# Conditioned two-layer network with Fourier mixing, attention, gated recurrences and an MLP

A Trainium2 kernel in raw Bass, and a series of changes to it. Each change is traced through the code, then its result is given.

Each phase runs as numbered weight units: SP loads a unit into Wraw, ACT copies it into Whi, Pool subtracts to make Wlo, and PE multiplies and raises acc_ready. A two-slot ring holds the weights, and two accumulator halves, acc(0) and acc(1) in PSUM banks 0 to 3, hold the products until ACT or DVE evacuates them and raises acc_free. Banks 4 to 7 mainly serve the work beside the units: transposes, norm sums and, in the hg phase, diagonal, level, state and output products; the attention scores take banks 0 to 5. Every engine runs its own program, ordered by counting semaphores whose targets follow from unit, tile, head and level numbers, and PE, ACT and DVE meet at a rendezvous between groups of phases.

## The inputs

The reference program's inputs, by name, type and shape:

~~~text
x: float32 [1, 1024, 1024]
c: float32 [1, 1024]
ctx: float32 [1, 256, 1024]
c_ctx: float32 [1024]
norm_g: float32 [2, 1024]
ada_w: float32 [2, 1024, 3072]
ada_b: float32 [2, 3072]
even_w_in: float32 [1, 1024, 3072]
even_q_norm: float32 [1, 64]
even_k_norm: float32 [1, 64]
even_lambda_q1: float32 [1, 64]
even_lambda_k1: float32 [1, 64]
even_lambda_q2: float32 [1, 64]
even_lambda_k2: float32 [1, 64]
even_subln: float32 [1, 128]
even_w_out: float32 [1, 1024, 1024]
odd_w_in: float32 [1, 1024, 4096]
odd_conv_w: float32 [1, 3, 1024]
odd_w_out: float32 [1, 1024, 1024]
lb_logits_2: float32 [1, 1024]
norm_mix_2: float32 [1, 1024]
w_in_2: float32 [1, 1024, 8192]
conv_w_2: float32 [1, 4, 1024]
conv_b_2: float32 [1, 1024]
w_r_2: float32 [1, 4, 256, 256]
b_r_2: float32 [1, 1024]
w_i_2: float32 [1, 4, 256, 256]
b_i_2: float32 [1, 1024]
lam_2: float32 [1, 1024]
hg_norm_2: float32 [1, 128]
w_out_2: float32 [1, 1024, 1024]
norm_mlp_2: float32 [1, 1024]
w_up_2: float32 [1, 1024, 4096]
w_down_2: float32 [1, 4096, 1024]
norm_final_2: float32 [1024]
~~~

## The kernel

This version passes the check below. Parts that the changes do not touch are left out, as marked.

~~~python
import concourse.bass as bass
from concourse import mybir
import numpy as np
F32 = mybir.dt.float32
F32R = mybir.dt.float32r
I32 = mybir.dt.int32
ALU = mybir.AluOpType
ACT = mybir.ActivationFunctionType
AX = mybir.AxisListType
P = 128
D = 1024
N = 1024
NC = 256
NK = NC + N
KT = D // P
NT = N // P
GRID_W = 64
GROUPS = 4
HEADS = 4
DH = 64
HG_HEADS = 8
LEVELS = 7
EPS = 1e-6
LAM_INIT = 0.8 - 0.6 * float(np.exp(-0.3 * 0))
SCALE = DH ** -0.5
F_MIN = 1e-30
RG_C = 8.0
# ... lines 28 to 33 left out
HALF_ROWS = ("even_q_norm", "even_k_norm")
LAMBDAS = ("even_lambda_q1", "even_lambda_k1", "even_lambda_q2", "even_lambda_k2")
def columns_of(params):
    at, out = 0, {}
    for name, rows in params:
        out[name] = at
        at += rows
    return out, at
COL1, N1 = columns_of(PARAMS1)
COL2, N2 = columns_of(PARAMS2)
PHASES = [("four", 4), ("q", 4), ("k", 4), ("v", 4), ("g", 8), ("eo", 8), ("oi", 32), ("oo", 8),
          ("rg", 32), ("hg", 40), ("ho", 8), ("mlp", 64)]
BASE = {}
# ... lines 47 to 50 left out
UNITS = _at
def shape_tables():
# ... lines 53 to 71 left out
    for lev in range(LEVELS):
        L = 1 << lev
# ... lines 74 to 80 left out
def build(nc, I, out_dram, x_scratch):
    names = {}
    def sem(name):
        if name not in names:
            names[name] = nc.alloc_semaphore(name)
        return names[name]
    base = 16512
    def at(name, offset, shape, dt=F32):
        return nc.alloc_sbuf_tensor_at(name, [P] + list(shape), dt, offset=base + offset)
    KB = 1024
# ... lines 91 to 101 left out
    M = at("M", c0 + 2560, [48, 2])
# ... lines 103 to 108 left out
    ZERO = Dv[:, 24:32]
    LB = Dv[:, 32:40]
    OMLB = Dv[:, 40:48]
    SPL = Dv[:, 48:56]
    EPSC = Dv[:, 56:57]
    NLAM = Dv[:, 57:58]
    SUBG = Dv[:, 58:59]
    NSPL = Dv[:, 64:72]
    y0 = 92 * KB
    x0 = y0 + 32 * KB
    t0 = x0 + 32 * KB
    Y = at("Y", y0, [KT, N])
    X = at("X", x0, [KT, N])
    adaW = at("adaW", y0, [4, KT, 256])
    rows = at("rows", t0, [2, P])
    xs = at("xs", t0 + 1 * KB, [2, D])
    Xc = at("Xc", t0 + 9 * KB, [KT, NC])
    sq = at("sq", t0 + 17 * KB, [2, N])
    Rn = at("Rn", t0 + 25 * KB, [N])
    tn = at("tn", t0 + 1 * KB, [2, N])
    hc0 = t0 + 52992 - 16 * KB
    Hch = at("Hch", hc0, [KT, NC], F32R)
    Hcl = at("Hcl", hc0 + 8 * KB, [KT, NC], F32R)
    AB = at("AB", x0, [NT, GROUPS, 2, P])
# ... lines 133 to 154 left out
    cv = at("cv", t0 + 9 * KB, [N])
    sg = at("sg", t0 + 13 * KB, [N])
    cv2 = at("cv2", t0 + 17 * KB, [N])
    xp = at("xp", t0, [N + 3])
    xc = at("xc", t0 + 5 * KB, [2, N])
    xch = at("xch", t0 + 13 * KB, [2, N], F32R)
    xcl = at("xcl", t0 + 21 * KB, [2, N], F32R)
    gel = at("gel", t0 + 29 * KB, [2, N])
    ra = at("ra", t0 + 37 * KB, [2, N])
    ru = at("ru", t0 + 45 * KB, [N])
    hq = at("hq", t0, [N])
    hk = at("hk", t0 + 4 * KB, [N])
    hF = at("hF", t0 + 8 * KB, [N])
    hR = at("hR", t0 + 12 * KB, [N])
    hZ = at("hZ", t0 + 16 * KB, [2, N])
    hP = at("hP", t0 + 24 * KB, [N])
    hkt = at("hkt", t0 + 28 * KB, [N])
    hvt = at("hvt", t0 + 32 * KB, [N])
    hg = at("hg", t0 + 36 * KB, [N])
    hm = at("hm", t0 + 40 * KB, [N])
    ho = at("ho", t0 + 44 * KB, [N])
    hS = at("hS", t0 + 48 * KB, [P])
    mk = at("mk", t0 + 48 * KB + 512, [LEVELS, 64], I32)
    Uh = at("Uh", y0, [KT, N], F32R)
    Ul = at("Ul", t0, [KT, N], F32R)
    ut = at("ut", t0 + 32 * KB, [2, N])
    sq2 = at("sq2", t0 + 40 * KB, [2, N])
    os_ = at("os_", t0 + 9 * KB, [2, D])
    PS = nc.alloc_psum_tensor("PS", [P, 4096], F32)
    def acc(s):
        return PS[:, s * 1024:(s + 1) * 1024]
    def bank(b, n=512, off=0):
        return PS[:, b * 512 + off:b * 512 + off + n]
    w_loaded = [sem("w_loaded0"), sem("w_loaded1")]
    raw_free = sem("raw_free")
    hi_ready, lo_ready = sem("hi_ready"), sem("lo_ready")
    acc_ready = sem("acc_ready")
    acc_free = [sem("acc_free0"), sem("acc_free1")]
    def got(eng, i, n, b):
        eng.wait_ge(acc_ready, i * n + (b + 3))
    NORM = {"nx": 0, "nc": 1, "n1": 2, "n2": 3, "n3": 4, "n4": 5}
    SPLIT = {"eo": 0, "oo": 1, "ho": 2, "mlp": 3}
    def evacuated(eng, i, n, b):
        eng.wait_ge(acc_free[b % 2], i * (n // 2) + (b // 2 + 2))
    phase_end = sem("phase_end")
    met = {"pe": 0, "act": 0, "dve": 0}
    def rendezvous(name, eng):
        met[name] += 1
        eng.drain().then_inc(phase_end, 1)
        eng.wait_ge(phase_end, 3 * met[name])
    nW = I
    def mat(ap):
        return ap.rearrange("(k p) m -> p k m", p=P)
# ... lines 208 to 216 left out
    def sp_program(sp):
        def unit_from(u, slot, dst, src):
            need = sp.snap(u + 1)
            sp.wait_ge(sem("rows_cleared"), 1)
            sp.wait_ge(lo_ready, need)
            sp.dma_start(dst, src).then_inc(w_loaded[slot], 16)
        def units(phase, n_iter, cols, m):
            n = len(cols)
            with sp.Fori(1, n_iter + 1) as i:
                for j, (off, step) in enumerate(cols):
                    col = sp.snap(i * step + (off - step))
                    unit_from(i * n + (BASE[phase] + j - n), j % 2, Wraw[:, j % 2, :, :], m[:, :, bass.ds(col, P)])
# ... lines 229 to 289 left out
        for t in range(NT):
            sp.wait_ge(sem("os_ready"), t + 1)
            sp.dma_start(orow[:, t, :], os_[:, t % 2, :]).then_inc(sem(f"stored{t % 2}"), 16)
        sp.wait_ge(sem("stored0"), 16 * (NT // 2))
        sp.wait_ge(sem("stored1"), 16 * (NT // 2))
    n_params = sum(2 if n in HALF_ROWS else 1 for n, _ in PARAMS1 + PARAMS2)
    def pool_program(pool):
        def split(u, slot, tiles=KT):
            pool.wait_ge(hi_ready, u + 1)
            pool.tensor_tensor(Wlo[:, slot, 0:tiles, :], Wraw[:, slot, 0:tiles, :],
                               Whi[:, slot, 0:tiles, :].bitcast(F32), ALU.subtract).then_inc(lo_ready, 1)
        def splits(a, b):
            with pool.Fori(0, (b - a) // 2) as i:
                for s in range(2):
                    split(i * 2 + (a + s), (a + s) % 2)
        pool.sem_inc(lo_ready, 2)
        splits(0, BASE["eo"])
        pool.wait_ge(phase_end, 2 * 3)
        pool.memset(qs[:, :, :, :], 0.0)
        pool.drain()
        with pool.Fori(0, 16) as j:
            for s in range(2):
                h, c = pool.snap(j // 4), pool.snap((j % 4) * 256 + s * 128)
                pool.wait_ge(sem("s_psum"), j * 4 + (2 * s + 2))
                for m in range(2):
                    r = slice(64 * m, 64 * m + 64)
                    pool.tensor_copy(qs[r, s, m, :].rearrange("p (a n) -> p a n", a=1), qT[r, bass.ds(h, 1), bass.ds(c, P)]).then_inc(sem("qs_ready"), 1)
                    pool.drain()
        splits(BASE["eo"], BASE["rg"])
        with pool.Fori(0, 4) as i:
            for j in range(8):
                split(i * 8 + (BASE["rg"] + j), j % 2, 4 if j in (4, 5) else KT)
        splits(BASE["hg"], UNITS)
    gate = lambda l: 24 * l + 16
    COPY, IDN, SQRT, SQUARE = ACT.Copy, ACT.Identity, ACT.Sqrt, ACT.Square
    def act_program(act):
        def split(u, slot, load, tiles=KT):
            act.wait_ge(w_loaded[slot], load)
            act.wait_ge(acc_ready, u + 1)
            act.activation(Whi[:, slot, 0:tiles, :], Wraw[:, slot, 0:tiles, :], COPY).then_inc(hi_ready, 1)
        def split_next(i, n, b, tiles=KT):
            b += 1
            if b < UNITS:
                split(i * n + b, b % 2, i * (8 * n) + 16 * (b // 2 + 1), tiles)
        def norm(tag, src, n, tiles_hi, shift, b0, squares=True):
            for k in range(KT if squares else 0):
                act.wait_ge(sem("sq_free"), KT * NORM[tag] + k + 1)
                act.activation(sq[:, k % 2, 0:n], src[:, k, 0:n], SQUARE).then_inc(sem("sq_ready"), 1)
            act.wait_ge(sem("sq_free"), KT * (NORM[tag] + 1) + 2)
            act.activation(Rn[:, 0:n], bank(b0, n), SQRT, bias=EPSC, scale=1.0 / D).then_inc(sem("rms_root"), 1)
            if tiles_hi is None:
                return
            for k in range(KT):
                act.wait_ge(sem("scaled"), KT * NORM[tag] + k + 1)
                act.activation(tiles_hi[:, k, 0:n], tn[:, k % 2, 0:n], IDN, bias=shift(k)).then_inc(sem("norm_hi"), 1)
        def square(i, n, b, k, s, tag):
            evacuated(act, i, n, b)
            act.wait_ge(sem("sq_free"), k + (KT * NORM[tag] + 1))
            act.activation((sq2 if tag == "n4" else sq)[:, s, :], X[:, k, :], SQUARE).then_inc(sem("sq_ready"), 1)
        def split_y(tag):
            for k in range(KT):
                act.activation(Hh[:, k, :], Y[:, k, :], COPY).then_inc(sem("y_hi"), 1)
        act.wait_ge(sem("p1_ready"), 1)
        act.activation(cs[:, :, 0], P1[:, COL1["c"]:COL1["c"] + 8], ACT.Silu).then_inc(sem("cs_ready"), 1)
        act.activation(cs[:, :, 1], P1[:, COL1["c_ctx"]:COL1["c_ctx"] + 8], ACT.Silu).then_inc(sem("cs_ready"), 1)
        act.wait_ge(sem("lb_shifted"), 1)
# ... lines 356 to 401 left out
        with act.Fori(0, 2) as i:
            for s in range(2):
# ... lines 404 to 408 left out
                act.activation(qsq[:, N:NK], bank(6, NC), COPY)
                act.drain().then_inc(acc_free[s], 1)
        act.wait_ge(sem("vfm_free"), 5)
        act.wait_ge(sem("qR_free"), 9)
        with act.Fori(0, 2) as i:
            for s in range(2):
                split_next(i, 2, BASE["g"] + s)
                got(act, i, 2, BASE["g"] + s)
                act.wait_ge(sem("sg_free"), i * 2 + (s + 1))
                act.activation((qsq, qR)[s][:, 0:N], acc(s), ACT.Silu).then_inc(acc_free[s], 1)
        with act.Fori(0, 2) as i:
            for s in range(2):
                split_next(i, 2, BASE["g"] + 4 + s)
                got(act, i, 2, BASE["g"] + 4 + s)
                act.activation(Y[:, i * 2 + (4 + s), :], acc(s), ACT.Silu).then_inc(acc_free[s], 1)
        rendezvous("act", act)
        def exps(i, s, m):
            if m == 0:
                act.wait_ge(sem("o_psum"), i + (s + 1))
            act.wait_ge(sem("negmax"), i * 2 + (2 * s + m + 1))
            act.activation(prob[:, s, m, :], PS[:, 1536 * m:1536 * m + NK], ACT.Exp, bias=acol[:, s, 2 + m:3 + m],
                           scale=SCALE, accum_out=acol[:, s, 4 + m:5 + m]).then_inc(sem("exp_ready"), 1)
        def weights_out(i, s, g):
            n = 4 if g < 2 else 2
            act.wait_ge(sem("pt_psum"), i * 3 + (3 * s + g + 1))
            act.activation(probT[:, s, 4 * g:4 * g + n, :], bank(6 + g % 2, n * P).rearrange("p (t n) -> p t n", n=P),
                           COPY).then_inc(sem("pt_ready"), 1)
        def output_out(i, s):
            act.wait_ge(sem("o_psum"), i + (s + 3))
            act.activation(obig[:, i + s, :], bank(7, P), IDN, scale=acol[:, s, 6:7]).then_inc(sem("o_ready"), 1)
        def tile_pair(i, s, back):
            weights_out(back, 1 - s, 0)
            weights_out(back, 1 - s, 1)
            exps(i, s, 0)
            weights_out(back, 1 - s, 2)
            exps(i, s, 1)
            output_out(back, 1 - s)
        exps(0, 0, 0)
        exps(0, 0, 1)
        with act.Fori(0, 15) as j:
            tile_pair(j * 2, 1, j * 2)
            tile_pair(j * 2 + 2, 0, j * 2)
# ... lines 451 to 454 left out
        act.wait_ge(sem("ossq"), 1)
        act.activation(ocol[:, 32:64], ocol[:, 0:32], SQRT, bias=EPSC, scale=1.0 / (2 * DH)).then_inc(sem("oroot"), 1)
        rendezvous("act", act)
        act.dma_start(X[:, :, :].rearrange("p k n -> p (k n)"), x_scratch).then_inc(sem("x_back"), 16)
# ... lines 459 to 464 left out
        with act.Fori(0, 8) as i:
# ... lines 466 to 468 left out
            act.wait_ge(sem("cgs_free"), i + 1)
            act.activation(cgs[:, :], acc(0), COPY).then_inc(acc_free[0], 1)
            split_next(i, 4, b + 1)
            split_next(i, 4, b + 2)
            got(act, i, 4, b + 2)
            act.wait_ge(sem("osg_free"), i + 1)
            act.activation(sg[:, :], acc(0), ACT.Silu).then_inc(acc_free[0], 1)
            split_next(i, 4, b + 3)
        rendezvous("act", act)
# ... lines 478 to 483 left out
        with act.Fori(0, 4) as i:
            b = BASE["rg"]
            for m in range(2):
                split_next(i, 8, b + m)
                got(act, i, 8, b + m)
                act.wait_ge(sem("xp_free"), i * 2 + (m + 1))
                act.activation(xp[:, 3:3 + N], acc(m), COPY).then_inc(acc_free[m], 1)
                act.wait_ge(sem("xc_ready"), i * 2 + (m + 1))
                act.activation(xch[:, m, :], xc[:, m, :], COPY).then_inc(sem("xch_ready"), 1)
            for m in range(2):
                split_next(i, 8, b + 2 + m, 4 if m == 1 else KT)
                got(act, i, 8, b + 2 + m)
                act.wait_ge(sem("scan_done"), i * 2 + (m + 1))
                act.activation(gel[:, m, :], acc(m), ACT.Gelu_apprx_tanh).then_inc(acc_free[m], 1)
            split_next(i, 8, b + 4, 4)
            got(act, i, 8, b + 4)
            act.activation(ra[:, 1, :], bank(4, N), ACT.Sigmoid, bias=P2[:, bass.ds(i * 2 + (COL2["b_r_2"] + 1), 1)]).then_inc(sem("rg_psum_read"), 1)
            act.activation(ra[:, 0, :], acc(0), ACT.Sigmoid, bias=P2[:, bass.ds(i * 2 + COL2["b_r_2"], 1)]).then_inc(acc_free[0], 1)
            split_next(i, 8, b + 5)
            got(act, i, 8, b + 5)
            act.activation(Y[:, i * 2 + 1, :], bank(6, N), ACT.Sigmoid, bias=P2[:, bass.ds(i * 2 + (COL2["b_i_2"] + 1), 1)]).then_inc(sem("rg_psum_read"), 1)
            act.activation(Y[:, i * 2, :], acc(1), ACT.Sigmoid, bias=P2[:, bass.ds(i * 2 + COL2["b_i_2"], 1)]).then_inc(acc_free[1], 1)
            for m in range(2):
                act.drain()
                act.wait_ge(sem("ru_free"), i * 2 + (m + 1))
                act.activation(ru[:, :], ra[:, m, :], ACT.Tanh, scale=NSPL[:, bass.ds(i * 2 + m, 1)])
                act.drain()
                act.activation(ra[:, m, :], ra[:, m, :], ACT.Exp, scale=SPL[:, bass.ds(i * 2 + m, 1)]).then_inc(sem("a_ready"), 1)
                act.wait_ge(sem("w_ready"), i * 2 + (m + 1))
                act.activation(ru[:, :], xp[:, 3:3 + N], SQRT).then_inc(sem("root_ready"), 1)
            for m in range(2):
                split_next(i, 8, b + 6 + m)
                got(act, i, 8, b + 6 + m)
                act.wait_ge(sem("scan_done"), i * 2 + (2 + m + 1))
                act.activation(ra[:, m, :], acc(m), ACT.Sigmoid).then_inc(acc_free[m], 1)
        act.dma_start(mk[:, :, :].rearrange("p a b -> p (a b)"), nW["masks"]).then_inc(sem("mk_loaded"), 16)
        rendezvous("act", act)
        with act.Fori(0, 4) as i:
            for s in range(2):
                b = BASE["hg"] + 5 * s
                split_next(i, 10, b)
                got(act, i, 10, b)
                act.wait_ge(sem("head_done"), i * 2 + (s + 1))
                act.activation(hq[:, :], acc(b % 2), ACT.Silu).then_inc(acc_free[b % 2], 1)
                split_next(i, 10, b + 1)
                got(act, i, 10, b + 1)
                act.activation(hF[:, :], acc((b + 1) % 2), ACT.Sigmoid)
                act.activation(hk[:, :], acc((b + 1) % 2), ACT.Sigmoid, scale=-1.0).then_inc(acc_free[(b + 1) % 2], 1)
                split_next(i, 10, b + 2)
                got(act, i, 10, b + 2)
                act.activation(ho[:, :], acc(b % 2), COPY).then_inc(acc_free[b % 2], 1)
                act.wait_ge(sem("vt_psum"), i * 2 + (s + 1))
                act.activation(hvt[:, :], bank(6, N), COPY).then_inc(sem("vt_ready"), 1)
                split_next(i, 10, b + 3)
                got(act, i, 10, b + 3)
                act.activation(hg[:, :], acc((b + 1) % 2), ACT.Silu).then_inc(acc_free[(b + 1) % 2], 1)
                split_next(i, 10, b + 4)
                act.wait_ge(sem("kt_psum"), i * 2 + (s + 1))
                act.activation(hkt[:, :], bank(6, N), COPY).then_inc(sem("kt_ready"), 1)
                got(act, i, 10, b + 4)
                act.activation(hm[:, :], acc(b % 2), ACT.Sigmoid).then_inc(acc_free[b % 2], 1)
                act.wait_ge(sem("ho_psum"), i * 2 + (s + 1))
                act.activation(hk[:, :], bank(4, N), SQUARE).then_inc(sem("hosq"), 1)
                act.wait_ge(sem("hossq"), i * 2 + (s + 1))
                act.activation(hF[:, :], bank(6, N), SQRT, bias=EPSC, scale=1.0 / P).then_inc(sem("horoot"), 1)
        rendezvous("act", act)
        split_y("ho")
# ... lines 551 to 555 left out
        def mlp_chunk(c, last):
            for k in range(8):
                split_next(c, 16, BASE["mlp"] + k)
                got(act, c, 16, BASE["mlp"] + k)
                act.wait_ge(sem("ut_free"), c * 8 + (k + 1))
                act.activation(ut[:, k % 2, :], acc(k % 2), ACT.Relu).then_inc(acc_free[k % 2], 1)
                act.wait_ge(sem("usq_ready"), c * 8 + (k + 1))
                act.activation(Uh[:, k, :], sq2[:, k % 2, :], COPY).then_inc(sem("uh_ready"), 1)
# ... lines 564 to 577 left out
    def dve_program(dve):
# ... lines 579 to 594 left out
        def split_y(tag):
            for k in range(KT):
                dve.wait_ge(sem("y_hi"), KT * SPLIT[tag] + k + 1)
                tt(Hl[:, k, :], Y[:, k, :], Hh[:, k, :].bitcast(F32), ALU.subtract).then_inc(sem("y_lo"), 1)
        def residual(tag, layer):
            with dve.Fori(0, 4) as i:
                for s in range(2):
                    got(dve, i, 2, BASE[tag] + s)
                    k = i * 2 + s
                    if layer is None:
                        tt(X[:, k, :], X[:, k, :], acc(s), ALU.add).then_inc(acc_free[s], 1)
                    else:
                        stt(X[:, k, :], acc(s), M[:, i * 2 + (gate(layer) + s), 0:1], X[:, k, :], ALU.mult,
                            ALU.add).then_inc(acc_free[s], 1)
            dve.drain()
# ... lines 610 to 661 left out
        dve.drain()
        ts(OMLB, LB, -1.0, 1.0, ALU.mult, ALU.add)
        ts(SUBG, P1[:, COL1["even_subln"]:COL1["even_subln"] + 1], 1.0 - LAM_INIT, None, ALU.mult)
        with dve.Fori(0, 6) as i:
            for s in range(4):
                dve.wait_ge(sem("ada_psum"), i * 4 + (s + 1))
                k = i * 8 + 2 * s
                bias = P1[:, bass.ds(k + COL1["ada_b"], 2)].rearrange("p (a b) -> p a b", b=1).to_broadcast([P, 2, 2])
                tt(M[:, bass.ds(k, 2), :], bank(4 + s, 4, 256).rearrange("p (a b) -> p a b", b=2), bias, ALU.add).then_inc(sem("m_ready"), 1)
        dve.drain()
        for dst, l, c in ((A0, 0, 0), (A0c, 0, 1), (A1, 1, 0)):
            stt(dst, M[:, 24 * l + 8:24 * l + 16, c], 1.0, P1[:, COL1["norm_g"] + 8 * l:COL1["norm_g"] + 8 * l + 8], ALU.add, ALU.mult)
        dve.wait_ge(sem("lamexp"), 1)
        tt(NLAM, small[:, 9:10], small[:, 8:9], ALU.subtract)
        dve.drain()
        ts(NLAM, NLAM, -LAM_INIT, None, ALU.add)
        dve.drain()
        dve.wait_ge(sem("xt_free"), NT + 2 + 2)
        norm("nx", X, N, Hh, Hl, lambda k: A0[:, k:k + 1], lambda k: M[:, k, 0:1])
        norm("nc", Xc, NC, Hch, Hcl, lambda k: A0c[:, k:k + 1], lambda k: M[:, k, 1:2])
        dve.wait_ge(sem("x_saved"), 16)
        rendezvous("dve", dve)
        with dve.Fori(0, 2) as i:
            for s in range(2):
                dve.wait_ge(sem("chan_psum"), i * 2 + (s + 1))
                dve.tensor_copy(AB[:, :, i * 2 + s, :, :].rearrange("p t a c -> p t (a c)"),
                                bank(4, 2048).rearrange("p (t x) -> p t x", t=NT)).then_inc(sem("ab_ready"), 1)
        for j in range(2):
            dve.wait_ge(sem("fourier_psum"), j + 1)
            dve.tensor_copy(Y[:, 0:4, j * 512:(j + 1) * 512], PS[:, 0:2048].rearrange("p (g n) -> p g n", g=4)).then_inc(sem("fourier_free"), 1)
        dve.wait_ge(sem("rope_loaded"), 16)
        for ph, n, dst, off in (("q", N, qT, 0), ("k", NK, kT, NC)):
            g = P1[:, COL1[f"even_{ph}_norm"]:COL1[f"even_{ph}_norm"] + 1]
            with dve.Fori(0, 2) as i:
                for s in range(2):
                    dve.wait_ge(sem("qroot"), i * 2 + ((0 if ph == "q" else 4) + s + 1))
                    dve.reciprocal(qR[:, 0:n], qR[:, 0:n])
                    dve.drain()
                    stt(qz[:, :], acc(s), g, qR[:, 0:N], ALU.mult, ALU.mult).then_inc(acc_free[s], 1)
                    if ph == "k":
                        stt(kT[:, i * 2 + s, 0:NC], bank(6, NC), g, qR[:, N:NK], ALU.mult, ALU.mult).then_inc(sem("ctx_free"), 1)
# ... lines 703 to 722 left out
        def front(i, s):
            for m in range(2):
                dve.wait_ge(sem("s_psum"), i * 2 + (2 * s + m + 5))
                dve.reduce_max(acol[:, s, m:m + 1], PS[:, 1536 * m:1536 * m + NK], AX.X)
                dve.drain()
                ts(acol[:, s, 2 + m:3 + m], acol[:, s, m:m + 1], -SCALE, None, ALU.mult).then_inc(sem("negmax"), 1)
        def combine(i, s):
            dve.wait_ge(sem("exp_ready"), i * 2 + (2 * s + 2))
            dve.reciprocal(acol[:, s, 6:8], acol[:, s, 4:6])
            dve.drain()
            stt(acol[:, s, 8:9], acol[:, s, 4:5], acol[:, s, 7:8], NLAM, ALU.mult, ALU.mult)
            dve.drain()
            stt(prob[:, s, 0, :], prob[:, s, 1, :], acol[:, s, 8:9], prob[:, s, 0, :], ALU.mult, ALU.add).then_inc(sem("weights_ready"), 1)
        front(0, 0)
        combine(0, 0)
# ... lines 738 to 751 left out
        dve.wait_ge(sem("oroot"), 1)
        dve.reciprocal(ocol[:, 64:96], ocol[:, 32:64])
        dve.drain()
        for b in range(8):
            dve.wait_ge(sem("osc_free"), b + 1)
            tt(osc[:, b % 2, :, :], obig[:, 4 * b:4 * b + 4, :],
               ocol[:, 64 + 4 * b:68 + 4 * b].rearrange("p (a b) -> p a b", b=1).to_broadcast([P, 4, P]), ALU.mult).then_inc(sem("osc_ready"), 1)
            dve.wait_ge(sem("oT_psum"), b + 1)
            yv = Y[:, 4 + b // 2, (b % 2) * 512:(b % 2) * 512 + 512]
            stt(yv, bank(6 + b % 2), SUBG, yv, ALU.mult, ALU.mult).then_inc(sem("oT_free"), 1)
        rendezvous("dve", dve)
        split_y("eo")
        dve.wait_ge(sem("x_back"), 16)
# ... lines 765 to 770 left out
        with dve.Fori(0, 8) as i:
# ... lines 772 to 774 left out
            got(dve, i, 4, b + 1)
            tt(up[:, 1:1 + N], acc(1), cgs[:, :], ALU.mult).then_inc(acc_free[1], 1)
            dve.drain().then_inc(sem("cgs_free"), 1)
            ts(cv[:, :], up[:, 0:N], w[0], None, ALU.mult)
# ... lines 779 to 786 left out
            got(dve, i, 4, b + 3)
            tt(Y[:, i, :], cv2[:, :], acc(1), ALU.mult).then_inc(acc_free[1], 1)
        rendezvous("dve", dve)
        split_y("oo")
# ... lines 791 to 794 left out
        with dve.Fori(0, 4) as i:
# ... lines 796 to 809 left out
            for m in range(2):
# ... lines 811 to 817 left out
                dve.drain()
                stt(tmp, tmp, 1.0, ru[:, :], ALU.add, ALU.mult).then_inc(sem("w_ready"), 1)
                dve.wait_ge(sem("root_ready"), i * 2 + (m + 1))
                tt(yf, yf, ru[:, :], ALU.mult).then_inc(sem("ru_free"), 1)
                dve.drain()
                dve.tensor_tensor_scan(tmp, ra[:, m, :], yf, 0.0, ALU.mult, ALU.add)
                dve.drain()
                tt(yf, tmp, gel[:, m, :], ALU.mult).then_inc(sem("scan_done"), 1)
            dve.drain().then_inc(sem("xp_free"), 1)
            for m in range(2):
                evacuated(dve, i, 8, b + 6 + m)
                tt(Y[:, i * 2 + m, :], Y[:, i * 2 + m, :], ra[:, m, :], ALU.mult)
            dve.drain()
        rendezvous("dve", dve)
        def level_scores(i, s, lev):
            L = 1 << lev
            dve.wait_ge(sem("mk_loaded"), 16)
            dve.wait_ge(sem("level_psum"), i * 14 + (7 * s + lev + 1))
            dve.copy_predicated(hP[:, :].rearrange("p (c b two l) -> p c b two l", c=8, two=2, l=L)[:, :, :, 1, :],
                                mk[:, lev:lev + 1, :].to_broadcast([P, 8, 64]).rearrange("p c (b l) -> p c b l", l=L),
                                bank(4 + lev % 2).rearrange("p (c b l) -> p c b l", c=8, l=L)).then_inc(sem("level_read"), 1)
        dve.wait_ge(sem("mk_loaded"), 16)
        with dve.Fori(0, 4) as i:
            for s in range(2):
                b = BASE["hg"] + 5 * s
                hd = i * 2 + s
                omlb, lb = OMLB[:, bass.ds(hd, 1)], LB[:, bass.ds(hd, 1)]
                dve.memset(hR[:, :], 1.0)
                evacuated(dve, i, 10, b + 1)
                ts(hF[:, :], hF[:, :], omlb, lb, ALU.mult, ALU.add)
                ts(hk[:, :], hk[:, :], omlb, None, ALU.mult).then_inc(sem("hk_ready"), 1)
                dve.drain()
                ts(hF[:, :], hF[:, :], F_MIN, None, ALU.max)
                for lev in range(LEVELS):
                    L = 1 << lev
                    v = lambda x: x.rearrange("p (b two l) -> p b two l", two=2, l=L)
                    F4, R4, Z4 = v(hF[:, :]), v(hR[:, :]), v(hZ[:, lev % 2, :])
                    dve.drain()
                    dve.wait_ge(sem("z_free"), i * 14 + (7 * s + lev + 1))
                    tt(Z4[:, :, 1, :], v(hq[:, :])[:, :, 1, :], F4[:, :, 1, :], ALU.mult)
                    tt(Z4[:, :, 0, :], v(hk[:, :])[:, :, 0, :], R4[:, :, 0, :], ALU.mult).then_inc(sem("z_ready"), 1)
                    dve.drain()
                    nb = N // (2 * L)
                    tt(R4[:, :, 0, :], R4[:, :, 0, :], F4[:, :, 1, L - 1:L].to_broadcast([P, nb, L]), ALU.mult)
                    dve.drain()
                    tt(F4[:, :, 1, :], F4[:, :, 1, :], F4[:, :, 0, L - 1:L].to_broadcast([P, nb, L]), ALU.mult)
                    if lev:
                        level_scores(i, s, lev - 1)
                    else:
                        dve.wait_ge(sem("diag_psum"), hd + 1)
                        tt(hP[:, :].rearrange("p (c t) -> p c t", t=P), bank(4, N).rearrange("p (c t) -> p c t", t=P),
                           identb, ALU.mult).then_inc(sem("diag_read"), 1)
                dve.drain()
                tt(hk[:, :], hk[:, :], hR[:, :], ALU.mult).then_inc(sem("kend_ready"), 1)
                tt(hq[:, :], hq[:, :], hF[:, :], ALU.mult)
                level_scores(i, s, LEVELS - 1)
                dve.drain()
                for c in range(1, 8):
                    dve.wait_ge(sem("kv_psum"), hd + 1)
                    Sc, kv = hR[:, c * P:(c + 1) * P], bank(6, P, (c - 1) * P)
                    if c == 1:
                        dve.tensor_copy(Sc, kv)
# ... lines 880 to 882 left out
                dve.drain().then_inc(sem("states_ready"), 1)
                dve.wait_ge(sem("horoot"), hd + 1)
                dve.reciprocal(hF[:, :], hF[:, :])
                evacuated(dve, i, 10, b + 4)
# ... lines 887 to 914 left out
    def pe_program(pe):
        mm = pe.matmul
        def products(i, n, b, rhs, start=0, kt=KT, first=False):
# ... lines 918 to 930 left out
            last.then_inc(acc_ready, 1)
        def unit(i, n, b, rhs=(Hh, Hl), first=False):
            products(i, n, b, rhs, first=first)
        def norm_sum(tag, n, b0, k, s, start=False, stop=False):
            ring = sq2 if tag == "n4" else sq
            pe.wait_ge(sem("sq_ready"), k + (KT * NORM[tag] + 1))
            for c in range(0, n, 512):
                w = min(512, n - c)
                ins = mm(PS[:, b0 * 512 + c:b0 * 512 + c + w], ones, ring[:, s, c:c + w], start=start, stop=stop)
            ins.then_inc(sem("sq_free"), 1)
        def norm_sums(tag, n, b0):
            for k in range(KT):
                norm_sum(tag, n, b0, k, k % 2, k == 0, k == KT - 1)
        def h_tile(tag):
            return lambda k: pe.wait_ge(sem("norm_lo"), KT * NORM[tag] + k + 1)
# ... lines 946 to 954 left out
        pe.transpose(bank(6, N1), rows[0:N1, 0, :], ident[0:N1, 0:N1])
        pe.transpose(bank(6, N2, 128), rows[0:N2, 1, :], ident[0:N2, 0:N2]).then_inc(sem("p_psum"), 1)
        for t in range(NT + 2):
            pe.wait_ge(sem(f"xs_loaded{t % 2}"), 16 * (t // 2 + 1))
            pe.wait_ge(sem("xt_free"), t + 1)
            for k in range(KT):
                ins = pe.transpose(acc(t % 2)[:, k * P:(k + 1) * P], xs[:, t % 2, k * P:(k + 1) * P], ident)
            ins.then_inc(sem("xt_ready"), 1)
            pe.drain().then_inc(sem("xs_free"), 1)
        pe.wait_ge(sem("cs_ready"), 2)
        with pe.Fori(0, 6) as i:
            for s in range(4):
                pe.wait_ge(sem(f"ada_loaded{s}"), i * 16 + 16)
                pe.wait_ge(sem("m_ready"), i * 4 + (s + 1))
                for m in range(2):
                    for k in range(KT):
                        ins = mm(bank(4 + s, 2, 256 + 2 * m), adaW[:, s, k, m * P:(m + 1) * P], cs[:, k, :], start=(k == 0), stop=(k == KT - 1))
                ins.then_inc(sem("ada_psum"), 1)
                pe.drain().then_inc(sem("ada_free"), 1)
        pe.wait_ge(sem("m_ready"), 24 + 4)
        pe.wait_ge(sem("lamprod"), 1)
        mm(bank(7, 2), ones[0:64, :], small[0:64, 16:18], start=True, stop=True).then_inc(sem("lamsum"), 1)
        norm_sums("nx", N, 4)
        norm_sums("nc", NC, 6)
        rendezvous("pe", pe)
        pe.wait_ge(sem("chan_loaded"), 16)
        def chan_dft(i, s):
            pe.wait_ge(acc_free[s], i * 1 + 2)
            pe.wait_ge(sem("ab_ready"), i * 2 + (s + 1))
            for t in range(NT):
                ins = mm(bank(4 + t // 2, 256, (t % 2) * 256), uf[:, s, t * P:(t + 1) * P], chan[:, :], start=True, stop=True)
            ins.then_inc(sem("chan_psum"), 1)
            pe.drain().then_inc(sem("uf_free"), 1)
# ... lines 988 to 992 left out
        with pe.Fori(0, 2) as j:
            for q in range(16):
                pe.wait_ge(sem(f"piece_loaded{q % 8}"), j * 32 + 16 * (q // 8 + 1))
                if q == 0:
                    pe.wait_ge(sem("fourier_free"), j + 1)
                for g in range(GROUPS):
                    ins = mm(bank(g), AB[:, q // 2, g, q % 2, :], piece[:, q % 8, :], start=(q == 0), stop=(q == 15))
                if q == 15:
                    ins.then_inc(sem("fourier_psum"), 1)
                pe.drain().then_inc(sem("piece_free"), 1)
        pe.wait_ge(sem("fourier_free"), 3)
        for ph in ("q", "k", "v"):
            with pe.Fori(0, 2) as i:
# ... lines 1006 to 1035 left out
        def scores(i, s, m, first=False):
            h = pe.snap(i // 8)
            pe.wait_ge(sem("qs_ready"), i * 2 + (2 * s + 2))
            if not first:
                pe.wait_ge(sem("exp_ready"), i * 2 + (2 * s + m - 1))
            for c in range(0, NK, 512):
                w = min(512, NK - c)
                ins = mm(PS[:, 1536 * m + c:1536 * m + c + w].rearrange("p (a n) -> p a n", a=1), qs[:, s, m, :],
                         kT[:, bass.ds(h, 1), c:c + w], start=True, stop=True)
            ins.then_inc(sem("s_psum"), 1)
        def turn(i, s, g, first=False):
            if g == 0:
                pe.wait_ge(sem("weights_ready"), i + (s + 1))
            if g == 1 and not first:
                pe.wait_ge(sem("o_ready"), i + s)
            elif g == 2 or (g == 0 and not first):
                pe.wait_ge(sem("pt_ready"), i * 3 + (3 * s + g // 2))
            for t in range(4 * g, min(4 * g + 4, 10)):
                ins = pe.transpose(bank(6 + g % 2, P, (t % 4) * P), prob[:, s, 0, t * P:(t + 1) * P], ident)
            ins.then_inc(sem("pt_psum"), 1)
        def output(i, s):
            hc = pe.snap((i // 8) * P)
            pe.wait_ge(sem("pt_ready"), i * 3 + (3 * s + 3))
            for t in range(10):
                ins = mm(bank(7, P), probT[:, s, t, :], vT[:, t, bass.ds(hc, P)], start=(t == 0), stop=(t == 9))
            ins.then_inc(sem("o_psum"), 1)
        def tile_pair(i, s, back, first=False):
            scores(i, s, 0)
            turn(back, 1 - s, 0, first)
            turn(back, 1 - s, 1, first)
            scores(i, s, 1)
            turn(back, 1 - s, 2, first)
            output(back, 1 - s)
# ... lines 1069 to 1085 left out
        def dense(ph, tag, norm_tag):
            unit(0, 2, BASE[ph], first=lambda k: pe.wait_ge(sem("y_lo"), KT * SPLIT[ph] + k + 1))
            unit(0, 2, BASE[ph] + 1)
            norm_sum(norm_tag, N, 4, 0, 0, start=True)
            with pe.Fori(1, 4) as i:
                unit(i, 2, BASE[ph])
                norm_sum(norm_tag, N, 4, i * 2 - 1, 1)
                unit(i, 2, BASE[ph] + 1)
                norm_sum(norm_tag, N, 4, i * 2, 0)
            norm_sum(norm_tag, N, 4, 7, 1, stop=True)
# ... lines 1096 to 1101 left out
        with pe.Fori(0, 4) as i:
            b = BASE["rg"]
            for j in range(8):
# ... lines 1105 to 1108 left out
                pe.wait_ge(lo_ready, i * 8 + (b + j + 3))
                pe.wait_ge(acc_free[slot], i * 4 + ((b + j) // 2 + 1))
                if j == 4:
                    pe.wait_ge(sem("xcl_ready"), i * 2 + 2)
# ... lines 1113 to 1123 left out
        with pe.Fori(0, 4) as i:
            for s in range(2):
                b = BASE["hg"] + 5 * s
                hd = i * 2 + s
                unit(i, 10, b)
                unit(i, 10, b + 1)
                unit(i, 10, b + 2)
                pe.wait_ge(sem("hk_ready"), hd + 1)
                pe.wait_ge(sem("head_done"), hd + 1)
                for c in range(8):
                    t = slice(c * P, (c + 1) * P)
                    ins = mm(bank(4, P, c * P), hk[:, t], hq[:, t], start=True, stop=True)
                ins.then_inc(sem("diag_psum"), 1)
                evacuated(pe, i, 10, b + 2)
                for c in range(8):
                    ins = pe.transpose(bank(6, P, c * P), ho[:, c * P:(c + 1) * P], ident)
                ins.then_inc(sem("vt_psum"), 1)
                def level(lev):
                    L = 1 << lev
                    pe.wait_ge(sem("z_ready"), i * 14 + (7 * s + lev + 1))
                    if lev < 2:
                        pe.wait_ge(sem("diag_read"), hd + 1)
                    else:
                        pe.wait_ge(sem("level_read"), i * 14 + (7 * s + lev - 1))
                    for c in range(8):
                        z = hZ[:, lev % 2, c * P:(c + 1) * P]
                        right = z.rearrange("p (b two l) -> p b two l", two=2, l=L)[:, :, 1, :]
                        ins = mm(bank(4 + lev % 2, 64, c * 64).rearrange("p (b l) -> p b l", l=L), z, right, start=True, stop=True)
                    ins.then_inc(sem("level_psum"), 1)
                    pe.drain().then_inc(sem("z_free"), 1)
                level(0)
                level(1)
                unit(i, 10, b + 3)
                for lev in range(2, LEVELS):
                    level(lev)
                pe.wait_ge(sem("kend_ready"), hd + 1)
                pe.wait_ge(sem("vt_ready"), hd + 1)
                for c in range(8):
                    ins = pe.transpose(bank(6, P, c * P), hk[:, c * P:(c + 1) * P], ident)
                ins.then_inc(sem("kt_psum"), 1)
                pe.wait_ge(sem("kt_ready"), hd + 1)
                for c in range(7):
                    t = slice(c * P, (c + 1) * P)
                    ins = mm(bank(6, P, c * P), hkt[:, t], hvt[:, t], start=True, stop=True)
                ins.then_inc(sem("kv_psum"), 1)
                unit(i, 10, b + 4)
                pe.wait_ge(sem("states_ready"), hd + 1)
                for c in range(8):
                    t = slice(c * P, (c + 1) * P)
                    ins = mm(bank(4, P, c * P), hvt[:, t], hP[:, t], start=True, stop=(c == 0))
                    if c:
                        ins = mm(bank(4, P, c * P), hR[:, t], hq[:, t], start=False, stop=True)
                ins.then_inc(sem("ho_psum"), 1)
                pe.wait_ge(sem("hosq"), hd + 1)
                for c in range(2):
                    ins = mm(bank(6 + c), ones, hk[:, c * 512:(c + 1) * 512], start=True, stop=True)
# ... lines 1180 to 1182 left out
        def mlp_chunk(c, last):
            for j in range(8):
                unit(c, 16, BASE["mlp"] + j, first=h_tile("n3") if j == 0 else False)
            for j in range(8):
                unit(c, 16, BASE["mlp"] + 8 + j, (Uh, Ul),
                     first=(lambda k: pe.wait_ge(sem("ul_ready"), c * 8 + (k + 1))) if j == 0 else False)
                if last and j:
                    norm_sum("n4", N, 4, j - 1, (j - 1) % 2, start=(j == 1))
# ... lines 1191 to 1207 left out
_TABLES = ("basic", "chan_dft", "token_dft", "rope", "masks")
_INS = ["x", "ctx", "ada_w", "even_w_in", "even_w_out", "odd_w_in", "odd_w_out", "w_in_2", "w_r_2", "w_i_2",
        "w_out_2", "w_up_2", "w_down_2"] + [n for n, _ in PARAMS1] + [n for n, _ in PARAMS2]
def kernel(**inputs):
# ... lines 1212 to 1217 left out
    for name, a in named.items():
        a = np.ascontiguousarray(a)
        arrays[f"in_{name}"] = a
        aps[name] = nc.dram_tensor(f"in_{name}", a.shape, mybir.dt.from_np(a.dtype), kind="ExternalInput").ap()
    out = nc.dram_tensor("out", (1, N, D), F32, kind="ExternalOutput").ap()
    x_scratch = nc.dram_tensor("x_scratch", (P, KT * N), F32).ap()
# ... lines 1224 to 1227 left out
~~~

## The check

Each version is built for the chip and then run in the instruction-level simulator with its race detector on. The run must end, and the outputs must be finite and agree with the reference within bounds. A version can fail by a data race (a PSUM bank conflict among them), a semaphore race, a deadlock, NaN or inf, wrong values, a read of memory that it has not written, or a refusal by the build. The simulator fills memory that was never written with NaN and refuses most reads of bytes that still belong to an earlier tile.

## Change 1, to the kernel above

~~~diff
--- before.py
+++ after.py
@@ -437,11 +437,11 @@
             act.wait_ge(sem("o_psum"), i + (s + 3))
             act.activation(obig[:, i + s, :], bank(7, P), IDN, scale=acol[:, s, 6:7]).then_inc(sem("o_ready"), 1)
         def tile_pair(i, s, back):
+            exps(i, s, 0)
             weights_out(back, 1 - s, 0)
             weights_out(back, 1 - s, 1)
-            exps(i, s, 0)
+            exps(i, s, 1)
             weights_out(back, 1 - s, 2)
-            exps(i, s, 1)
             output_out(back, 1 - s)
         exps(0, 0, 0)
         exps(0, 0, 1)
@@ -538,10 +538,10 @@
                 got(act, i, 10, b + 3)
                 act.activation(hg[:, :], acc((b + 1) % 2), ACT.Silu).then_inc(acc_free[(b + 1) % 2], 1)
                 split_next(i, 10, b + 4)
+                got(act, i, 10, b + 4)
+                act.activation(hm[:, :], acc(b % 2), ACT.Sigmoid).then_inc(acc_free[b % 2], 1)
                 act.wait_ge(sem("kt_psum"), i * 2 + (s + 1))
                 act.activation(hkt[:, :], bank(6, N), COPY).then_inc(sem("kt_ready"), 1)
-                got(act, i, 10, b + 4)
-                act.activation(hm[:, :], acc(b % 2), ACT.Sigmoid).then_inc(acc_free[b % 2], 1)
                 act.wait_ge(sem("ho_psum"), i * 2 + (s + 1))
                 act.activation(hk[:, :], bank(4, N), SQUARE).then_inc(sem("hosq"), 1)
                 act.wait_ge(sem("hossq"), i * 2 + (s + 1))
@@ -829,13 +829,6 @@
                 tt(Y[:, i * 2 + m, :], Y[:, i * 2 + m, :], ra[:, m, :], ALU.mult)
             dve.drain()
         rendezvous("dve", dve)
-        def level_scores(i, s, lev):
-            L = 1 << lev
-            dve.wait_ge(sem("mk_loaded"), 16)
-            dve.wait_ge(sem("level_psum"), i * 14 + (7 * s + lev + 1))
-            dve.copy_predicated(hP[:, :].rearrange("p (c b two l) -> p c b two l", c=8, two=2, l=L)[:, :, :, 1, :],
-                                mk[:, lev:lev + 1, :].to_broadcast([P, 8, 64]).rearrange("p c (b l) -> p c b l", l=L),
-                                bank(4 + lev % 2).rearrange("p (c b l) -> p c b l", c=8, l=L)).then_inc(sem("level_read"), 1)
         dve.wait_ge(sem("mk_loaded"), 16)
         with dve.Fori(0, 4) as i:
             for s in range(2):
@@ -848,6 +841,9 @@
                 ts(hk[:, :], hk[:, :], omlb, None, ALU.mult).then_inc(sem("hk_ready"), 1)
                 dve.drain()
                 ts(hF[:, :], hF[:, :], F_MIN, None, ALU.max)
+                dve.wait_ge(sem("diag_psum"), hd + 1)
+                tt(hP[:, :].rearrange("p (c t) -> p c t", t=P), bank(4, N).rearrange("p (c t) -> p c t", t=P),
+                   identb, ALU.mult).then_inc(sem("diag_read"), 1)
                 for lev in range(LEVELS):
                     L = 1 << lev
                     v = lambda x: x.rearrange("p (b two l) -> p b two l", two=2, l=L)
@@ -861,16 +857,14 @@
                     tt(R4[:, :, 0, :], R4[:, :, 0, :], F4[:, :, 1, L - 1:L].to_broadcast([P, nb, L]), ALU.mult)
                     dve.drain()
                     tt(F4[:, :, 1, :], F4[:, :, 1, :], F4[:, :, 0, L - 1:L].to_broadcast([P, nb, L]), ALU.mult)
-                    if lev:
-                        level_scores(i, s, lev - 1)
-                    else:
-                        dve.wait_ge(sem("diag_psum"), hd + 1)
-                        tt(hP[:, :].rearrange("p (c t) -> p c t", t=P), bank(4, N).rearrange("p (c t) -> p c t", t=P),
-                           identb, ALU.mult).then_inc(sem("diag_read"), 1)
-                dve.drain()
+                    dve.wait_ge(sem("mk_loaded"), 16)
+                    dve.wait_ge(sem("level_psum"), i * 14 + (7 * s + lev + 1))
+                    dve.copy_predicated(hP[:, :].rearrange("p (c b two l) -> p c b two l", c=8, two=2, l=L)[:, :, :, 1, :],
+                                        mk[:, lev:lev + 1, :].to_broadcast([P, 8, 64]).rearrange("p c (b l) -> p c b l", l=L),
+                                        bank(4 + lev % 2).rearrange("p (c b l) -> p c b l", c=8, l=L)).then_inc(sem("level_read"), 1)
+                dve.drain().then_inc(sem("scores_ready"), 1)
                 tt(hk[:, :], hk[:, :], hR[:, :], ALU.mult).then_inc(sem("kend_ready"), 1)
                 tt(hq[:, :], hq[:, :], hF[:, :], ALU.mult)
-                level_scores(i, s, LEVELS - 1)
                 dve.drain()
                 for c in range(1, 8):
                     dve.wait_ge(sem("kv_psum"), hd + 1)
@@ -1128,16 +1122,16 @@
                 unit(i, 10, b)
                 unit(i, 10, b + 1)
                 unit(i, 10, b + 2)
+                evacuated(pe, i, 10, b + 2)
+                for c in range(8):
+                    ins = pe.transpose(bank(6, P, c * P), ho[:, c * P:(c + 1) * P], ident)
+                ins.then_inc(sem("vt_psum"), 1)
                 pe.wait_ge(sem("hk_ready"), hd + 1)
                 pe.wait_ge(sem("head_done"), hd + 1)
                 for c in range(8):
                     t = slice(c * P, (c + 1) * P)
                     ins = mm(bank(4, P, c * P), hk[:, t], hq[:, t], start=True, stop=True)
                 ins.then_inc(sem("diag_psum"), 1)
-                evacuated(pe, i, 10, b + 2)
-                for c in range(8):
-                    ins = pe.transpose(bank(6, P, c * P), ho[:, c * P:(c + 1) * P], ident)
-                ins.then_inc(sem("vt_psum"), 1)
                 def level(lev):
                     L = 1 << lev
                     pe.wait_ge(sem("z_ready"), i * 14 + (7 * s + lev + 1))
@@ -1154,8 +1148,10 @@
                 level(0)
                 level(1)
                 unit(i, 10, b + 3)
-                for lev in range(2, LEVELS):
+                for lev in range(2, LEVELS - 1):
                     level(lev)
+                unit(i, 10, b + 4)
+                level(LEVELS - 1)
                 pe.wait_ge(sem("kend_ready"), hd + 1)
                 pe.wait_ge(sem("vt_ready"), hd + 1)
                 for c in range(8):
@@ -1166,7 +1162,6 @@
                     t = slice(c * P, (c + 1) * P)
                     ins = mm(bank(6, P, c * P), hkt[:, t], hvt[:, t], start=True, stop=True)
                 ins.then_inc(sem("kv_psum"), 1)
-                unit(i, 10, b + 4)
                 pe.wait_ge(sem("states_ready"), hd + 1)
                 for c in range(8):
                     t = slice(c * P, (c + 1) * P)
~~~

The change reorders the exps and weights_out calls in tile_pair, and in the hg phase moves the diagonal and vt work, unit b + 4 and the hm evacuation, and reads each level's scores in its own iteration. Two things are to be checked: whether the waits among PE, ACT and DVE can all be met in the new order, and whether banks 4 to 7 are read before being rewritten.

Write u for tile i + s. PE's tile_pair issues scores(u, 0), turns 0 and 1 of tile u - 1, scores(u, 1), turn 2 and output; ACT now asks in that order. exps(u, 0) needs negmax 2u + 1 and so scores(u, 0), which PE issues ahead of those turns. PE's own waits before it rewrites a score or transpose bank are unchanged, and exps, weights_out and output_out each keep their own order, so exp_ready, pt_ready and o_ready count as before.

In the hg body ACT's hm needs unit b + 4, which PE now issues before the kt_psum block; split_next(i, 10, b + 3) and the ho copy, both earlier on ACT, supply what that unit needs. DVE raises z_ready before it waits for level_psum of the same lev, and diag_read is raised ahead of the loop. Each wait is fed by earlier work.

In banks 4 and 5, levels 0 and 1 wait for diag_read, a later level waits for level_read 7 * hd + lev - 1, which covers level lev - 2, and the output products wait for states_ready. In banks 6 and 7, vt waits for ACT's ho copy, behind ACT's head_done wait; kt waits for vt_ready and kv for kt_ready.

Verdict: it passes the check.

Result: the version passed the check.

## Change 2, to the kernel above

~~~diff
--- before.py
+++ after.py
@@ -848,6 +848,9 @@
                 ts(hk[:, :], hk[:, :], omlb, None, ALU.mult).then_inc(sem("hk_ready"), 1)
                 dve.drain()
                 ts(hF[:, :], hF[:, :], F_MIN, None, ALU.max)
+                dve.wait_ge(sem("diag_psum"), hd + 1)
+                tt(hP[:, :].rearrange("p (c t) -> p c t", t=P), bank(4, N).rearrange("p (c t) -> p c t", t=P),
+                   identb, ALU.mult).then_inc(sem("diag_read"), 1)
                 for lev in range(LEVELS):
                     L = 1 << lev
                     v = lambda x: x.rearrange("p (b two l) -> p b two l", two=2, l=L)
~~~

The change adds the masked diagonal multiply into hP ahead of the level loop and keeps the same multiply in the loop's lev == 0 branch. Two things are to be checked: whether the count of diag_read per head agrees with PE's wait for hd + 1, and whether bank(4, N) still holds the diagonal products at every read of it.

The multiply into hP carries the increment of diag_read, and each head now issues it twice. PE's level(lev) with lev < 2 waits for hd + 1. In head 0 the multiply ahead of the loop raises the count to 1, so level(0) is let through while the second multiply is still to come. From head 1 on, 2 * hd already meets hd + 1 before either multiply.

bank(4, N) spans banks 4 and 5. The first multiply reads it after diag_psum and before its own diag_read, so that read holds. In iteration lev == 0 DVE then writes Z4 and raises z_ready, updates R4 and F4, and issues the second multiply, whose diag_psum wait is already met. The waits in level(0) are z_ready 1 and diag_read 1 alone, and its eight matmuls fill bank(4, 64, c * 64), all of bank 4. Nothing orders PE's write against DVE's second read. The Trainium skill's page "PSUM — Partial Sum Buffer" states that the hardware does not arbitrate such accesses, and a later read finds level 0 scores in place of diagonal products.

Verdict: it fails with a data race.

Result: the version failed with a data race.

~~~text
PsumBankConflict: PSUM bank conflict (core 0): DVE READ(PS) and the earlier PE WRITE(PS) both use PSUM bank 4, partitions 0-31, and nothing orders them: the earlier instruction is PE instruction #6767 and engine DVE is only synchronized with PE instructions through #6751. Two engines may not access one 2048-byte PSUM bank within the same 32-partition quadrant at the same time, reads included and whether or not their bytes overlap (here partitions 0-127 on PE and 0-127 on DVE): the bank is one single-ported RAM per partition and the hardware does not arbitrate. On trn2 the NEFF runs to completion and NRT reports TRAINIUM_NC_ERROR_TYPE_PSUM_COLLISION (NRT_EXEC_COMPLETED_WITH_ERR, code 1004), a colliding read can return corrupted data and a colliding Activation or DVE write is mostly dropped; measured for every pairing of a PE write, an Activation read or write and a DVE read or write in one block, clean across quadrants and across banks. Order the two with a semaphore wait, or put them on different banks. (neuron-cc's scheduler fences such pairs, in a pass concourse does not run; Tile serializes the accesses to each PSUM bank.)
[cut]
~~~

## Change 3, on top of change 1

~~~diff
--- before.py
+++ after.py
@@ -1132,6 +1132,10 @@
                     t = slice(c * P, (c + 1) * P)
                     ins = mm(bank(4, P, c * P), hk[:, t], hq[:, t], start=True, stop=True)
                 ins.then_inc(sem("diag_psum"), 1)
+                evacuated(pe, i, 10, b + 2)
+                for c in range(8):
+                    ins = pe.transpose(bank(6, P, c * P), ho[:, c * P:(c + 1) * P], ident)
+                ins.then_inc(sem("vt_psum"), 1)
                 def level(lev):
                     L = 1 << lev
                     pe.wait_ge(sem("z_ready"), i * 14 + (7 * s + lev + 1))
~~~

The change adds a block of transposes of ho into bank(6, P, c * P), with a vt_psum increment, after the diagonal products, while the same block before them stays. Two things are to be checked: whether vt_psum's count per head agrees with ACT's wait for i * 2 + (s + 1), and whether bank(6, N) is left unwritten while ACT copies it to hvt.

Each block of eight transposes ends in one increment of vt_psum, and the body now holds two blocks, so a head raises it by 2. ACT waits for i * 2 + (s + 1), one per head. In head 0 that is 1, which the first block alone supplies, so ACT is released to copy bank(6, N) into hvt with the second block still to come. From head 1 on, 2 * hd meets hd + 1 before the head's own transposes, a second fault that is reached later.

bank(6, N) is banks 6 and 7. After the first block PE waits for hk_ready and head_done, issues the diagonal matmuls into banks 4 and 5, and comes to the added block. Its only wait, `evacuated(pe, i, 10, b + 2)`, was already met for the first block. vt_ready, which ACT raises after the copy, is awaited only ahead of the kt transposes. So PE writes bank 6 while ACT may be reading it, with no semaphore between them. Both blocks transpose the same ho, but the Trainium skill's page "PSUM — Partial Sum Buffer" states that colliding reads return wrong data.

Verdict: it fails with a data race.

Result: the version failed with a data race.

~~~text
PsumBankConflict: PSUM bank conflict (core 0): Activation READ(PS) and the earlier PE WRITE(PS) both use PSUM bank 6, partitions 0-31, and nothing orders them: the earlier instruction is PE instruction #6762 and engine Activation is only synchronized with PE instructions through #6751. Two engines may not access one 2048-byte PSUM bank within the same 32-partition quadrant at the same time, reads included and whether or not their bytes overlap (here partitions 0-127 on PE and 0-127 on Activation): the bank is one single-ported RAM per partition and the hardware does not arbitrate. On trn2 the NEFF runs to completion and NRT reports TRAINIUM_NC_ERROR_TYPE_PSUM_COLLISION (NRT_EXEC_COMPLETED_WITH_ERR, code 1004), a colliding read can return corrupted data and a colliding Activation or DVE write is mostly dropped; measured for every pairing of a PE write, an Activation read or write and a DVE read or write in one block, clean across quadrants and across banks. Order the two with a semaphore wait, or put them on different banks. (neuron-cc's scheduler fences such pairs, in a pass concourse does not run; Tile serializes the accesses to each PSUM bank.)
[cut]
~~~
